# A change to a kernel

A Trainium2 kernel in Tile for eight cores. Each change is traced through the code before it is run; then its result is given, and at the end why.

## The inputs

From the reference program:

~~~python
D_MODEL = 1024
BATCH = 1
SEQ = 1024
DEPTH = 2
N_META = 16
EXPAND = 2
D_INNER = EXPAND * D_MODEL
BLOCK = 128
ROPE_THETA = 10000.0
EPS = 1e-6
NEG_INF = -1e30
MLA_HEADS = 8
MLA_Q_RANK = 384
MLA_KV_RANK = 256
MLA_NOPE = 128
MLA_ROPE = 64
MLA_QK = MLA_NOPE + MLA_ROPE
MLA_V = 128
MLA_WIDTH = MLA_HEADS * MLA_V
SWA_HEADS = 8
SWA_KV_HEADS = 2
SWA_REP = SWA_HEADS // SWA_KV_HEADS
SWA_HEAD_DIM = 128
SWA_WINDOW = 128
SWA_WIDTH = SWA_HEADS * SWA_HEAD_DIM
SWA_KV_WIDTH = SWA_KV_HEADS * SWA_HEAD_DIM
LRU_WIDTH = D_INNER
LRU_BLOCKS = 16
LRU_BLOCK_DIM = LRU_WIDTH // LRU_BLOCKS
LRU_C = 8.0
CONV_WIDTH = 4
CONV_PAD_LEFT = 2
CONV_PAD_RIGHT = 1
EVEN_SPLITS = (MLA_Q_RANK, MLA_KV_RANK, MLA_ROPE, SWA_WIDTH, SWA_KV_WIDTH, SWA_KV_WIDTH, D_INNER)
EVEN_IN = MLA_Q_RANK + MLA_KV_RANK + MLA_ROPE + SWA_WIDTH + 2 * SWA_KV_WIDTH + D_INNER
ODD_SPLITS = (LRU_WIDTH, D_INNER)
ODD_IN = LRU_WIDTH + D_INNER
N_EVEN = (DEPTH + 1) // 2
N_ODD = DEPTH // 2
~~~

The reference program's inputs, by name, type and shape, before any split over the cores:

~~~text
x: bfloat16 [1, 1024, 1024]
meta_tokens: bfloat16 [16, 1024]
norm_g: bfloat16 [2, 1024]
even_w_in: bfloat16 [1, 1024, 4288]
mla_g_q_lat: bfloat16 [1, 384]
mla_g_kv_lat: bfloat16 [1, 256]
mla_w_uq: bfloat16 [1, 384, 8, 192]
mla_w_ukv: bfloat16 [1, 256, 8, 256]
mla_g_qn: bfloat16 [1, 192]
mla_g_kn: bfloat16 [1, 192]
swa_g_qn: bfloat16 [1, 128]
swa_g_kn: bfloat16 [1, 128]
swa_sink: bfloat16 [1, 8]
even_w_out: bfloat16 [1, 2048, 1024]
odd_w_in: bfloat16 [1, 1024, 4096]
lru_conv_w: bfloat16 [1, 4, 2048]
lru_conv_b: bfloat16 [1, 2048]
lru_w_a: bfloat16 [1, 2, 16, 128, 128]
lru_b_a: bfloat16 [1, 2, 2048]
lru_w_x: bfloat16 [1, 2, 16, 128, 128]
lru_b_x: bfloat16 [1, 2, 2048]
lru_lambda: bfloat16 [1, 2, 2048]
odd_w_out: bfloat16 [1, 2048, 1024]
~~~

## The kernel

This version passes the check below. Parts that the changes do not touch are left out, as marked.

~~~python
import numpy as np
import concourse.bass as bass
from concourse import mybir
from concourse.replica_groups import PhysicalAddress, get_dma_mask_from_physical, logical_to_physical_core_id
BF = mybir.dt.bfloat16
FP = mybir.dt.float32
HF = mybir.dt.float16
ACT = mybir.ActivationFunctionType
ALU = mybir.AluOpType
AX = mybir.AxisListType
W8 = ("core_a", "core_b", "hbm")
GROUPS = [list(range(8))]
T = 1040
EPS = 1e-6
def input_shard_spec():
    return {
        "x": (None, W8, None),
        "mla_w_uq": (None, None, W8, None),
        "mla_w_ukv": (None, None, W8, None),
        "swa_sink": (None, W8),
        "lru_conv_w": (None, None, W8),
        "lru_conv_b": (None, W8),
# ... lines 23 to 30 left out
    def cs(dim):
        inv = (10000.0 ** (-np.arange(0, dim, 2, dtype=np.float32) / dim)).astype(np.float32)
        ang = pos[:, None] * inv[None, :]
        return np.cos(ang).astype(np.float32).T, np.sin(ang).astype(np.float32).T
# ... lines 35 to 69 left out
def kernel(tc, ins, outs):
    nc = tc.nc
    import contextlib
    te, ve, se, gp, sy = nc.tensor, nc.vector, nc.scalar, nc.gpsimd, nc.sync
# ... lines 74 to 79 left out
    def after(dma, ins_):
        tc.add_manual_dep(
            dma.ins, ins_.ins.name,
            mybir.DependencyInfo(mybir.DependencyClass.Sync, mybir.DependencyReason.DATA), reason="pace")
    LNEXP = "natural_log_exp_and_others"
    with contextlib.ExitStack() as es:
        cst = es.enter_context(tc.sbuf_pool(name="cst", bufs=1))
        esp = contextlib.ExitStack()
        psS = esp.enter_context(tc.tile_pool(name="psS", bufs=1, space=bass.MemoryType.PSUM))
        esa = contextlib.ExitStack()
        psA = esa.enter_context(tc.tile_pool(name="psA", bufs=1, space=bass.MemoryType.PSUM))
        def ph(shape=(128, 512), dt=FP, name="h"):
            return psA.tile(list(shape), dt, name=name, tag="h", bufs=6)
        def psw(shape, dt=FP, name="sw"):
            return psS.tile(shape, dt, name=name, tag="sw", bufs=1)
        def psm(shape, dt=FP, name="sm"):
            return psS.tile(shape, dt, name=name, tag="sm", bufs=1)
        es0 = contextlib.ExitStack()
        p0 = es0.enter_context(tc.sbuf_pool(name="p0", bufs=1))
        E = mybir.EngineType
        esm = contextlib.ExitStack()
        esm.enter_context(tc.manual_schedule(engines={E.PE, E.Activation, E.DVE}))
        R_, M_ = slice(0, 1024), slice(1024, 1040)
# ... lines 103 to 105 left out
        xt = cst.tile([128, 1024], BF, name="xt")
        xm = p0.tile([16, 1024], BF, name="xm", tag="th", bufs=2)
        xm2 = cst.tile([2, 1024], BF, name="xm2")
        con = cst.tile([128, con_np.shape[1]], BF, name="con")
        rowsg = cst.tile([16, 128], BF, name="rowsg")
        rows0 = cst.tile([32, 128], BF, name="rows0")
        rows1 = cst.tile([64, 128], BF, name="rows1")
        g0b = p0.tile([128, 1024], BF, name="g0b", tag="qraw")
        wrm = p0.tile([128, 512], BF, name="wrm", tag="warm")
        ve.memset(wrm[:], 0.0)
        ve.memset(rows0[:], 0.0)
        epsc = cst.tile([128, 1], FP, name="epsc")
        ve.memset(epsc[:], EPS)
        epsc2 = cst.tile([1, 1], FP, name="epsc2")
        gp.memset(rows1[:], 0.0)
        sy.dma_start(out=xt[:], in_=ins["x"][0])
        se.dma_start(out=xm[:], in_=ins["meta_tokens"][:, :])
        sy.dma_start(out=con[:, 0:576], in_=con_d[:, 0:576])
        se.dma_start(out=g0b[:], in_=ins["norm_g"][0:1, :].to_broadcast([128, 1024]))
        conh0 = con[:, 0:320].bitcast(HF)
        identh, onesh, perm64 = conh0[:, 0:128], conh0[:, 128:256], conh0[:, 256:320]
        identb, onesb = con[:, 320:448], con[:, 448:576]
# ... lines 128 to 131 left out
        GQL, GKL, GKR, SGK, SGQ = 0, 3, 5, 6, 7
        GQN, GQR, GKN = 0, 1, 2
        CW, CB, BA, BX, LAM = 4, 12, 14, 18, 22
        def row0(r, src, n=1, w=128):
            se.dma_start(out=rows0[r:r + n, 0:w], in_=src)
        def row1(r, src, n=1, lo=0, hi=128):
            sy.dma_start(out=rows1[r:r + n, lo:hi], in_=src)
        w_sp = p0.tile([128, 8, 1216], BF, name="w_sp", tag="A")
# ... lines 140 to 143 left out
        w_q = p0.tile([128, 8, 128], BF, name="w_q")
# ... lines 145 to 150 left out
        town = p0.tile([128, 4, 144], HF, name="town")
        sy.dma_start(out=town[:], in_=own_d[bass.ds(pid, 1)].rearrange("o p a f -> (o p) a f"))
        wps = ph(name="wps")
        def warm(n):
            for _ in range(n):
                te.matmul(wps[:], wrm[:, 0:128], wrm[:], start=True, stop=True)
        warm(14)
        def rstd(out, in_, d, tmp):
            p = in_.shape[0]
            se.activation(tmp, in_, ACT.Ln, bias=epsc[0:p, :], scale=1.0 / d)
            se.activation(out, tmp, ACT.Exp, scale=-0.5)
        zst = p0.tile([128, 1], FP, name="zst")
        zr = p0.tile([128, 1], FP, name="zr")
        zl = p0.tile([128, 1], FP, name="zl")
        mst = p0.tile([16, 1], FP, name="mst")
        mrs = p0.tile([16, 1], FP, name="mrs")
        mls = p0.tile([16, 1], FP, name="mls")
        junk = p0.tile([128, 1024], BF, name="junk", tag="mpt", bufs=3)
        junk2 = p0.tile([16, 1024], BF, name="junk2", tag="th", bufs=2)
# ... lines 170 to 174 left out
        zt = p0.tile([128, 1024], HF, name="zt", tag="mpt", bufs=3)
        zsend = p0.tile([128, 8, 128], HF, name="zsend")
        zc = p0.tile([128, 8, 144], HF, name="zc")
# ... lines 178 to 190 left out
        zall = p0.tile([128, 8, 8, 128], HF, name="zall")
        pace = p0.tile([1, 8], FP, name="pace")
        paced = []
        def nosync(a, b):
            tc.add_manual_dep(a.ins, b.ins.name,
                              mybir.DependencyInfo(mybir.DependencyClass.NoSync, mybir.DependencyReason.DATA),
                              reason="issue order")
        def gate_dma(trig):
            n = len(paced)
            m = gp.memset(pace[:, n:n + 1], 0.0)
            nosync(m, trig)
            paced.append(m)
            return m
        def coll(o, i, stream, **kw):
            with tc.collective(replica_groups=GROUPS, shared_outs=[o], sems=1, stream=stream) as cc:
                inc = cc.remote_dma_broadcast_einops(o, i, remote_sem=cc.sems[0], **kw)
                cc.wait_inc(cc.sems[0], inc, acquire=[o])
                return cc.last_trigger
        coll(zall[:], zsend[:], "s0", repeat="R p k f -> S p R k f")
        zm = p0.tile([16, 1024], HF, name="zm", tag="th", bufs=2)
# ... lines 211 to 215 left out
        def ld(o, i, a=None):
            d_ = sy.dma_start(out=o, in_=i)
            after(d_, zcopy if a is None else a)
        wuq = p0.tile([128, 3, 192], BF, name="wuq")
        ld(wuq[:], ins["mla_w_uq"][0, :, 0, :].rearrange("(k p) e -> p k e", p=128))
        wukv = p0.tile([128, 2, 256], BF, name="wukv")
        ld(wukv[:], ins["mla_w_ukv"][0, :, 0, :].rearrange("(k p) e -> p k e", p=128))
        ld(con[:, 576:], con_d[:, 576:])
        w_g = p0.tile([128, 8, 2, 128], BF, name="w_g", tag="wg")
# ... lines 225 to 237 left out
        sink = p0.tile([128, 1], BF, name="sink")
        sy.dma_start(out=sink[:], in_=ins["swa_sink"][0:1, 0:1].to_broadcast([128, 1]))
        SCQ, SKV, SKP, NA = 0, 384, 640, 768
        SKS, SVS, NB = 0, 256, 512
        sndA = p0.tile([128, NA], HF, name="sndA")
        sndB = p0.tile([128, NB], HF, name="sndB")
        met = p0.tile([128, 8, 16], HF, name="met")
        kp2 = p0.tile([128, 2, 144], HF, name="kp2")
        cols0 = cst.tile([128, 32], FP, name="cols0")
# ... lines 247 to 250 left out
        for col, nb in ((0, 3), (384, 2)):
            lp = ph([128, nb, 144], name="lp")
            lps.append(lp)
            for b in range(nb):
                for k in range(8):
                    te.matmul(lp[:, b], w_sp[:, k, col + b * 128:col + b * 128 + 128], zc[:, k],
                              start=k == 0, stop=k == 7)
            sq = p0.tile([128, nb, 144], BF, name="sq%d" % nb)
# ... lines 259 to 261 left out
        for k in range(8):
            te.matmul(pp[:], w_sp[:, k, 640:704], zc[:, k], start=k == 0, stop=k == 7)
        lst = [ph((128, 144), name="lst")[:] for _ in range(2)]
        rs = p0.tile([128, 2, 144], FP, name="lrs")
        rl = p0.tile([128, 2, 144], FP, name="lrl")
        def lat_stats(i, nb, dim):
            for b in range(nb):
                te.matmul(lst[i], onesb, lps[2 * i + 1][:, b], start=b == 0, stop=b == nb - 1)
            rstd(rs[:, i], lst[i], dim, rl[:, i])
        def lat_out(i, nb, off, mb):
            lp = lps[2 * i]
            r3 = rs[:, i:i + 1]
            ve.tensor_tensor(sndA[:, off:off + nb * 128].rearrange("p (b f) -> p b f", b=nb), lp[:, :, 0:128],
                             r3[:, :, 0:128].to_broadcast([128, nb, 128]), ALU.mult)
            return ve.tensor_tensor(met[:, mb:mb + nb], lp[:, :, 128:144],
                                    r3[:, :, 128:144].to_broadcast([128, nb, 16]), ALU.mult)
        lat_stats(0, 3, 384.0)
        psq = p0.tile([64, 144], BF, name="psq")
        se.activation(psq[:], pp[:], ACT.Square)
        lat_stats(1, 2, 256.0)
        pab = p0.tile([64, 2, 144], HF, name="pab")
        for q in range(2):
            ve.scalar_tensor_tensor(pab[:, q], pp[:], cols0[0:64, GKR:GKR + 1], town[0:64, 2 + q], ALU.mult, ALU.mult)
        pst = psw([128, 2, 144], name="pst")
        te.matmul(pst[:, 0], onesb[0:64, :], psq[:], start=True, stop=True)
        te.matmul(pst[0:64, 1], identh[0:64, 0:64], pab[:, 0], start=True, stop=False)
        te.matmul(pst[0:64, 1], perm64[0:64, :], pab[:, 1], start=False, stop=True)
        lat_out(0, 3, SCQ, 0)
# ... lines 290 to 296 left out
        latA = p0.tile([128, 8, NA], HF, name="latA")
        acopy = gate_dma(coll(latA[:], sndA[:], "s1", repeat="R p f -> S p R f"))
        ld(w_sp[:, :, 704:1216], win[:, :, 1728:2240], acopy)
        tab = p0.tile([128, 3, T], HF, name="tab", tag="C")
        ld(tab[:], tab_d[:, :, :], acopy)
        wuf = p0.tile([128, 3, 256], HF, name="wuf")
        wkf = p0.tile([128, 2, 256], HF, name="wkf")
# ... lines 304 to 311 left out
        gs = p0.tile([128, 2, T], HF, name="gs")
        CS = (slice(0, 512), slice(512, 1024))
        def gate(m, c, alloc, act=False):
            gb = alloc((128, 512), name="gb")
            for k in range(8):
                te.matmul(gb[:], w_g[:, k, m], zall[:, 4 * c:4 * c + 4, k, :], start=k == 0, stop=k == 7)
            (se.copy if act else ve.tensor_copy)(gs[:, m, CS[c]], gb[:])
        def gate_meta():
            gm = ph([128, 2, 16], name="gm")
            for m in range(2):
                for k in range(8):
                    te.matmul(gm[:, m], w_g[:, k, m], zc[:, k, 128:144], start=k == 0, stop=k == 7)
            ve.tensor_copy(gs[:, :, M_], gm[:])
        def silu(m):
            th = p0.tile([128, T], HF, name="thg", tag="th", bufs=2)
            se.activation(th[:], gs[:, m], ACT.Tanh, scale=0.5)
            ve.tensor_scalar(th[:], th[:], 1.0, 0.5, ALU.add, ALU.mult)
            ve.tensor_tensor(gs[:, m], th[:], gs[:, m], ALU.mult)
        sqq = p0.tile([128, T], BF, name="sqq", tag="th", bufs=2)
        qraw = p0.tile([128, T], HF, name="qraw", tag="qraw")
        qm = psm([128, 16], name="qm")
        for c in range(2):
            qb = ph(name="qb")
            for k in range(8):
                te.matmul(qb[:], w_q[:, k], zall[:, 4 * c:4 * c + 4, k, :], start=k == 0, stop=k == 7)
            se.activation(sqq[:, CS[c]], qb[:], ACT.Square)
            ve.tensor_scalar(qraw[:, CS[c]], qb[:], cols0[:, SGQ:SGQ + 1], None, ALU.mult)
        for k in range(8):
            te.matmul(qm[:], w_q[:, k], zc[:, k, 128:144], start=k == 0, stop=k == 7)
        se.activation(sqq[:, M_], qm[:], ACT.Square)
        ve.tensor_scalar(qraw[:, M_], qm[:], cols0[:, SGQ:SGQ + 1], None, ALU.mult)
        gate(1, 0, ph)
        gate(1, 1, ph, True)
        gate_meta()
        mq = ph([128, 3, 16], name="mq")
        def uqm(i, co):
            for k in range(3):
                te.matmul(mq[:, i], wuf[:, k, co:co + 128], met[:, k], start=k == 0, stop=k == 2)
        uqm(0, 0)
        uqm(1, 128)
        sq8 = p0.tile([128, 2, 16], BF, name="sq8")
        se.activation(sq8[:, 0], mq[:, 0], ACT.Square)
        se.activation(sq8[0:64, 1], mq[0:64, 1], ACT.Square)
        te.matmul(mq[:, 2], onesb, sq8[:, 0], start=True, stop=False)
        te.matmul(mq[:, 2], onesb[0:64, :], sq8[0:64, 1], start=False, stop=True)
        rs8 = p0.tile([128, 16], FP, name="rs8")
        rl8 = p0.tile([128, 16], FP, name="rl8")
        rstd(rs8[:], mq[:, 2], 192.0, rl8[:])
        ve.tensor_scalar(rs8[:], rs8[:], 192.0 ** -0.5, None, ALU.mult)
        def qstats(out, sqs, tiles=(8, 0, 1, 2, 3, 4, 5, 6, 7, 9)):
            for t in tiles:
                n, c, lo = (128, 8, 0) if t == 8 else (16, 8, 1024) if t == 9 else (128, t, t * 128)
                for i, (s_, pr) in enumerate(sqs):
                    te.matmul(out[0:n, c:c + 1], s_[0:pr, lo:lo + n], onesb[0:pr, 0:1],
                              start=i == 0, stop=i == len(sqs) - 1)
        def qscale(nsc, sc, ss, d):
            tmp = p0.tile(list(ss.shape), FP, name="qsl", tag="qsl", bufs=2)
            rstd(sc[:], ss[:], float(d), tmp[:])
            ve.tensor_scalar(nsc[:], sc[:], -float(d) ** -0.5, None, ALU.mult)
            ve.tensor_scalar(sc[:], sc[:], float(d) ** -0.5, None, ALU.mult)
        ssq = psw([128, 9], name="ssq")
        qstats(ssq, [(sqq, 128)])
        scq = p0.tile([128, 9], FP, name="scq")
        nscq = p0.tile([128, 9], FP, name="nscq")
        qscale(nscq, scq, ssq, 128)
        cols = cst.tile([128, 64], FP, name="cols")
        rps1 = psw([128, 64], BF, name="rps1")
        te.transpose(rps1[:], rows1[:], identb[0:64, 0:64])
        ve.tensor_copy(cols[:], rps1[:])
        mm_ = psm([128, 5, 16], name="mm_")
        ksq = p0.tile([128, T], BF, name="ksq", tag="sqt", bufs=2)
        rkb = p0.tile([128, T], FP, name="rkb", tag="D")
        k1T = p0.tile([128, T], HF, name="k1T")
        k2T = p0.tile([128, T], HF, name="k2T")
        q1T = p0.tile([128, T], HF, name="q1T")
        q2T = p0.tile([128, T], HF, name="q2T")
        sq1 = p0.tile([128, T], BF, name="sq1", tag="sqt", bufs=2)
        sq2 = p0.tile([128, T], BF, name="sq2", tag="th", bufs=2)
        tmg = p0.tile([128, T], HF, name="tmg")
        t_i = gp.tensor_scalar(tmg[:], tab[:, 2], cols[:, GQR:GQR + 1], 1.0, ALU.mult, ALU.mult)
        qab = p0.tile([128, 2, T], HF, name="qab")
        for q in range(2):
# ... lines 394 to 396 left out
        for c in range(2):
            kk = ph(name="k1p")
            k1p.append(kk)
            for k in range(2):
# ... lines 401 to 407 left out
        def uq(co, c):
            pb = ph(name="uq")
            for k in range(3):
                te.matmul(pb[:], wuf[:, k, co:co + 128],
                          latA[:, 4 * c:4 * c + 4, k * 128:k * 128 + 128], start=k == 0, stop=k == 2)
            return pb
        def q1(c):
            p_ = uq(0, c)
            ve.tensor_scalar(q1T[:, CS[c]], p_[:], cols[:, GQN:GQN + 1], None, ALU.mult)
            return p_
        def q2(c):
            p_ = uq(128, c)
            ve.tensor_tensor(q2T[:, CS[c]], p_[:], tmg[:, CS[c]], ALU.mult)
            se.activation(sq2[0:64, CS[c]], p_[0:64], ACT.Square)
        q10 = q1(0)
        for c in range(2):
            rk_ = ph(name="rkp")
            te.matmul(rk_[:], onesb, ksq[:, CS[c]], start=True, stop=False)
            te.matmul(rk_[:], selh, latA[:, 4 * c:4 * c + 4, SKP:SKP + 128], start=False, stop=True)
            se.activation(rkb[:, CS[c]], rk_[:], ACT.Ln, bias=epsc[:], scale=1.0 / 192)
        te.matmul(mm_[:, 4], onesb, ksq[:, M_], start=True, stop=False)
        te.matmul(mm_[:, 4], selh, met[:, 5], start=False, stop=True)
        se.activation(rkb[:, M_], mm_[:, 4], ACT.Ln, bias=epsc[:], scale=1.0 / 192)
        se.activation(sq1[:, CS[0]], q10[:], ACT.Square)
        spl = cst.tile([128, 4], FP, name="spl")
        ab = cst.tile([128, 4], FP, name="ab")
        bh = cst.tile([128, 8], FP, name="bh")
        ve.tensor_scalar(spl[:], cols[:, LAM:LAM + 4], -1.0, None, ALU.mult)
        ve.tensor_tensor(ab[:], spl[:], cols[:, LAM:LAM + 4], ALU.max)
        ve.scalar_tensor_tensor(q1T[:, M_], mq[:, 0], cols[:, GQN:GQN + 1], rs8[:], ALU.mult, ALU.mult)
        q8b = p0.tile([128, 16], FP, name="q8b")
        ve.tensor_tensor(q8b[:], mq[:, 1], rs8[:], ALU.mult)
        se.activation(ab[:], ab[:], ACT.Exp, scale=-1.0)
        se.activation(ab[:], ab[:], ACT.Ln, bias=1.0)
        kp = psw([128, 2, 144], name="kp")
        for b in range(2):
            for k in range(8):
                te.matmul(kp[:, b], w_sp[:, k, 704 + b * 128:704 + b * 128 + 128], zc[:, k],
                          start=k == 0, stop=k == 7)
        for c in range(2):
            se.activation(rkb[:, CS[c]], rkb[:, CS[c]], ACT.Exp, scale=-0.5)
        se.activation(rkb[:, M_], rkb[:, M_], ACT.Exp, scale=-0.5)
        sqk = p0.tile([128, 2, 144], BF, name="sqk")
        se.activation(sqk[:], kp[:], ACT.Square)
        q11 = q1(1)
        kst = ph([128, 2, 144], name="kst")
        te.matmul(kst[:], onesb, sqk[:], start=True, stop=True)
        for c in range(2):
            k2 = ph(name="k2p")
            k2p.append(k2)
            te.matmul(k2[:], duph, latA[:, 4 * c:4 * c + 4, SKP:SKP + 128], start=True, stop=True)
        krs = p0.tile([128, 2, 144], FP, name="krs")
        krl = p0.tile([128, 2, 144], FP, name="krl")
        rstd(krs[:], kst[:], 128.0, krl[:])
        se.activation(sq1[:, CS[1]], q11[:], ACT.Square)
        for c in range(2):
            ve.scalar_tensor_tensor(k1T[:, CS[c]], k1p[c][:], cols[:, GKN:GKN + 1], rkb[:, CS[c]], ALU.mult, ALU.mult)
        ve.scalar_tensor_tensor(k1T[:, M_], mm_[:, 2], cols[:, GKN:GKN + 1], rkb[:, M_], ALU.mult, ALU.mult)
        ve.tensor_tensor(k2T[:, M_], mm_[:, 3], rkb[:, M_], ALU.mult)
        np1 = ph([128, 256], name="np1")
        for k in range(8):
            te.matmul(np1[:], zc[:, k, 0:128], w_sp[:, k, 960:1216], start=k == 0, stop=k == 7)
        kn_ = p0.tile([128, 2, 144], HF, name="kn_")
        ve.scalar_tensor_tensor(kn_[:], kp[:], cols0[:, SGK:SGK + 1], krs[:], ALU.mult, ALU.mult)
        kab = p0.tile([128, 2, 2, 144], HF, name="kab")
# ... lines 473 to 476 left out
        q2(0)
        kro = psw([128, 2, 144], name="kro")
        te.matmul(kro[:], identh, kab[:, 0], start=True, stop=False)
        te.matmul(kro[:], permh, kab[:, 1], start=False, stop=True)
        ve.tensor_copy(sndB[:, SKS:SKS + 256].rearrange("p (b f) -> p b f", b=2), kro[:, :, 0:128])
        latB = p0.tile([128, 8, NB], HF, name="latB")
# ... lines 483 to 486 left out
        vv = p0.tile([128, 9, 128], HF, name="vv")
        for t0 in (0, 4, 8):
            nt = 4 if t0 < 8 else 1
            n = 128 if t0 < 8 else 16
            vp = ph([128, 4, 128], name="vp")
            for t in range(t0, t0 + nt):
                for k in range(2):
# ... lines 494 to 496 left out
        ve.tensor_copy(met[:, 6:8], kro[:, :, 128:144])
        ssm = ph([128, 8], name="ssm")
        qstats(ssm, [(sq1, 128), (sq2, 64)], range(8))
        scm = p0.tile([128, 8], FP, name="scm")
        nscm = p0.tile([128, 8], FP, name="nscm")
        qscale(nscm, scm, ssm, 192)
        w0 = cst.tile([128, 16, 1024], BF, name="w0")
# ... lines 504 to 506 left out
        w1r = cst.tile([128, 8, 4, 128], BF, name="w1r")
# ... lines 508 to 510 left out
        wlr = cst.tile([128, 2, 2, 2, 128], BF, name="wlr")
# ... lines 512 to 514 left out
        w1f = w1r.bitcast(HF) if hasattr(w1r, "bitcast") else w1r[:].bitcast(HF)
        ld(xm2[:], ins["meta_tokens"][bass.ds(pid * 2, 2), :], kcopy)
        se.preload_act_table(ACT.Tanh)
        ksT = p0.tile([128, T], HF, name="ksT")
        vsw = p0.tile([128, 8, 128], HF, name="vsw")
        vsmw = p0.tile([16, 128], HF, name="vsmw")
        def kv_swa():
            ve.tensor_copy(ksT[:, R_].rearrange("p (r f) -> p r f", r=8), latB[:, :, bass.ds(g4 * 128 + SKS, 128)])
            ve.tensor_copy(ksT[:, M_], met[:, bass.ds(g4 + 6, 1), :].rearrange("p a f -> p (a f)"))
            ve.tensor_copy(vsw[:], latB[:, :, bass.ds(g4 * 128 + SVS, 128)])
            ve.tensor_copy(vsmw[:], vsm[:, bass.ds(g4 * 128, 128)])
        nsink = p0.tile([128, 1], FP, name="nsink")
        ve.tensor_scalar(nsink[:], sink[:], -1.0, None, ALU.mult)
        ys = [cst.tile([128, 8, 130], BF, name="ys%d" % m) for m in range(2)]
        snm = p0.tile([128, 9], FP, name="snm")
        sl_ = p0.tile([128, 9], FP, name="sl_")
        gp.memset(snm[:], 0.0)
        gp.memset(sl_[:], 0.5)
        smr = p0.tile([128, 9], FP, name="smr")
        ssk = p0.tile([128, 9], FP, name="ssk")
        slv = p0.tile([128, 9], FP, name="slv")
        onec = p0.tile([128, 1], FP, name="onec")
        gp.memset(onec[:], -1.0)
        sinkf = p0.tile([128, 1], FP, name="sinkf")
        ve.tensor_copy(sinkf[:], sink[:])
        st = {}
        def kbs_of(t):
            if t == 8:
                return [(0, 0)], 0, 144, 128
            if 0 < t < 7:
                return [(0, t - 1), (128, t + 1), (256, t)], 0, 400, 384
            return [(128, 1 if t == 0 else 6), (256, t)], 128, 400, 384
        def swa_s(t):
            n = 128 if t < 8 else 16
            tc0 = t * 128
            qt = qsT[:, tc0:tc0 + n]
            sc = psw([128, 400], name="sc")
            st["sc", t] = sc
            if t == 8:
                te.matmul(sc[0:n, 0:128], qt, ksT[:, 0:128], start=True, stop=False)
                te.matmul(sc[0:n, 0:128], identb[0:16, 0:16], masks[0:16, 256:384], start=False, stop=True)
                te.matmul(sc[0:n, 128:144], qt, ksT[:, M_], start=True, stop=True)
            else:
                if 0 < t < 7:
                    te.matmul(sc[:, 0:256], qt,
                              ksT[:, R_].rearrange("p (b f) -> p b f", f=128)[:, t - 1:t + 2:2, :],
                              start=True, stop=False)
                    te.matmul(sc[:, 0:256], identb, masks[:, 0:256], start=False, stop=True)
                else:
                    kb = 1 if t == 0 else 6
                    mo = 128 if t == 0 else 0
                    te.matmul(sc[:, 128:256], qt, ksT[:, kb * 128:kb * 128 + 128], start=True, stop=False)
                    te.matmul(sc[:, 128:256], identb, masks[:, mo:mo + 128], start=False, stop=True)
                te.matmul(sc[:, 256:384], qt, ksT[:, tc0:tc0 + 128], start=True, stop=True)
                te.matmul(sc[:, 384:400], qt, ksT[:, M_], start=True, stop=True)
        def swa_max(t):
            n = 128 if t < 8 else 16
            _, lo, hi, _ = kbs_of(t)
            ve.tensor_reduce(smr[0:n, t:t + 1], st["sc", t][0:n, lo:hi], AX.X, ALU.max)
            ve.tensor_scalar(snm[0:n, t:t + 1], smr[0:n, t:t + 1], nscq[0:n, t:t + 1], nsink[0:n, :], ALU.mult, ALU.min)
        def swa_exp(t):
            n = 128 if t < 8 else 16
            _, lo, hi, _ = kbs_of(t)
            pt = p0.tile([128, 400], HF, name="spt", tag="spt", bufs=2)
            st["pt", t] = pt
            se.activation(pt[0:n, lo:hi], st["sc", t][0:n, lo:hi], ACT.Exp, bias=snm[0:n, t:t + 1],
                          scale=scq[0:n, t:t + 1], accum_out=sl_[0:n, t:t + 1])
            se.activation(ssk[0:n, t:t + 1], snm[0:n, t:t + 1], ACT.Exp, bias=sinkf[0:n, :])
        def swa_norm(t):
            n = 128 if t < 8 else 16
            _, lo, hi, _ = kbs_of(t)
            c_ = slice(t, t + 1)
            pt = st["pt", t]
            eng = gp if t < 7 else ve
            eng.tensor_tensor(slv[0:n, c_], sl_[0:n, c_], ssk[0:n, c_], ALU.add)
            if t < 7:
                gp.tensor_tensor(slv[0:n, c_], slv[0:n, c_], onec[0:n, :], ALU.pow)
            else:
                ve.reciprocal(slv[0:n, c_], slv[0:n, c_])
            eng.tensor_scalar(pt[0:n, lo:hi], pt[0:n, lo:hi], slv[0:n, c_], 1.0, ALU.mult, ALU.mult)
        def swa_tr(t):
# ... lines 596 to 601 left out
            for i, (co, kb) in enumerate(kbs):
                te.transpose(ptp[:, i, 0:n], pt[0:n, co:co + 128], identh[0:n, 0:n])
            te.transpose(ptp[0:16, 3, 0:n], pt[0:n, mcol:mcol + 16], identh[0:n, 0:n])
            pts = p0.tile([128, 4, 128], HF, name="pts", tag="pts", bufs=2)
            st["pts", t] = pts
            se.copy(pts[:, 0:nk, 0:n], ptp[:, 0:nk, 0:n])
            se.copy(pts[0:16, 3, 0:n], ptp[0:16, 3, 0:n])
        def swa_pv(t):
# ... lines 610 to 616 left out
            if t < 8:
                ve.tensor_tensor(ys[1][:, t, 0:128], op_[:, 0:128], gs[:, 1, t * 128:t * 128 + 128], ALU.mult)
            else:
                ve.tensor_tensor(ys[1][:, :, 128:130], op_[:, 0:16].rearrange("p (s f) -> p s f", s=8),
                                 gs[:, 1, M_].rearrange("p (s f) -> p s f", s=8), ALU.mult)
        sms = p0.tile([128, 8, 16], FP, name="sms")
        mxm = p0.tile([128, 8], FP, name="mxm")
        mxr = p0.tile([128, 8], FP, name="mxr")
        nmx = p0.tile([128, 8], FP, name="nmx")
        lsum = p0.tile([128, 3, 8], FP, name="lsum")
        pT = p0.tile([128, 9, T], HF, name="pT", tag="A")
        gp.memset(nmx[:], 0.0)
        gp.memset(lsum[:], 0.5)
        def mla_meta():
            smm = pmid([128, 8, 16], name="smm")
            for t in range(8):
                te.matmul(smm[:, t], q1T[:, t * 128:t * 128 + 128], k1T[:, M_], start=True, stop=False)
                te.matmul(smm[:, t], q2T[:, t * 128:t * 128 + 128], k2T[:, M_], start=False, stop=True)
            ve.tensor_reduce(mxm[:], smm[:], AX.X, ALU.max)
            ve.tensor_tensor(sms[:], smm[:], scm[:].unsqueeze(2).to_broadcast([128, 8, 16]), ALU.mult)
        m8 = {}
        def m8_s():
            t8 = m8["t"] = psm([128, 512], name="t8")
            s8 = m8["s"] = t8[:, 0:144].rearrange("p (b f) -> p b f", b=9)
            for kb in range(9):
                ks_, n = (slice(kb * 128, kb * 128 + 128), 128) if kb < 8 else (M_, 16)
                te.matmul(s8[0:n, kb], k1T[:, ks_], q1T[:, M_], start=kb == 0, stop=False, skip_group_check=True)
                te.matmul(s8[0:n, kb], k2T[:, ks_], q2T[:, M_], start=False, stop=False, skip_group_check=True)
        def m8_max():
            r8 = p0.tile([128, 16], BF, name="r8")
            ve.tensor_reduce(r8[:], m8["s"][:, 0:8].rearrange("p b f -> p f b"), AX.X, ALU.max)
            ve.tensor_tensor(r8[0:16], r8[0:16], m8["s"][0:16, 8], ALU.max)
            rt = psw([16, 128], BF, name="rt")
            te.transpose(rt[0:16, :], r8[:], identb)
            x8 = p0.tile([16, 1], FP, name="x8")
            ve.tensor_reduce(x8[:], rt[0:16, :], AX.X, ALU.max)
            d8 = p0.tile([16, 16], BF, name="d8")
            ve.tensor_scalar(d8[:], identb[0:16, 0:16], x8[:], -1.0, ALU.mult, ALU.mult)
            te.matmul(m8["s"][:, 0:8], onesb[0:16, :], d8[:].unsqueeze(1).to_broadcast([16, 8, 16]),
                      start=False, stop=True, skip_group_check=True)
            te.matmul(m8["s"][0:16, 8], onesb[0:16, 0:16], d8[:], start=False, stop=True, skip_group_check=True)
        def m8_exp():
            se.activation(pT[:, 0:8, M_], m8["s"][:, 0:8], ACT.Exp)
            se.activation(pT[0:16, 8, M_], m8["s"][0:16, 8], ACT.Exp)
        def m8_pv():
            o8 = m8["t"][:, 256:288].rearrange("p (b f) -> p b f", b=2)
            for kb in range(9):
                n = 128 if kb < 8 else 16
                te.matmul(o8[:, 0], vv[0:n, kb], pT[0:n, kb, M_], start=kb == 0, stop=kb == 8, skip_group_check=True)
            for kb in range(9):
                n = 128 if kb < 8 else 16
                te.matmul(o8[:, 1], onesb[0:n, :], pT[0:n, kb, M_], start=kb == 0, stop=kb == 8, skip_group_check=True)
            l8 = p0.tile([128, 16], FP, name="l8")
            ve.reciprocal(l8[:], o8[:, 1])
            y8 = m8["y"] = p0.tile([128, 16], FP, name="y8")
            ve.tensor_tensor(y8[:], o8[:, 0], l8[:], ALU.mult)
        def m8_y():
            ve.tensor_tensor(ys[0][:, :, 128:130], m8["y"][:].rearrange("p (s f) -> p s f", s=8),
                             gs[:, 0, M_].rearrange("p (s f) -> p s f", s=8), ALU.mult)
        def mla_s(t):
            n = 128 if t < 8 else 16
            ts_ = slice(t * 128, t * 128 + n)
            sb_ = pbig("ms")
            st["sb", t] = sb_
            for c in range(2):
                te.matmul(sb_[0:n, CS[c]], q1T[:, ts_], k1T[:, CS[c]], start=True, stop=False)
            for c in range(2):
                te.matmul(sb_[0:n, CS[c]], q2T[:, ts_], k2T[:, CS[c]], start=False, stop=True)
        def mla_max(t):
            n = 128 if t < 8 else 16
            ve.tensor_reduce(mxr[0:n, t:t + 1], st["sb", t][0:n], AX.X, ALU.max)
            ve.scalar_tensor_tensor(nmx[0:n, t:t + 1], mxr[0:n, t:t + 1], mxm[0:n, t:t + 1], nscm[0:n, t:t + 1],
                                    ALU.max, ALU.mult)
        def mla_exp(t):
            n = 128 if t < 8 else 16
            pt = p0.tile([128, T], HF, name="mpt", tag="mpt", bufs=3)
            st["mpt", t] = pt
            se.activation(pt[0:n, R_], st["sb", t][0:n], ACT.Exp, bias=nmx[0:n, t:t + 1], scale=scm[0:n, t:t + 1],
                          accum_out=lsum[0:n, 0, t:t + 1])
            se.activation(pt[0:n, M_], sms[0:n, t], ACT.Exp, bias=nmx[0:n, t:t + 1], accum_out=lsum[0:n, 1, t:t + 1])
        def mla_tr(t):
            n = 128 if t < 8 else 16
            ts_ = slice(t * 128, t * 128 + n)
            tp = pmid([128, 8, 128], HF, name="mtp")
            for kb in range(8):
                te.transpose(tp[:, kb, 0:n], st["mpt", t][0:n, kb * 128:kb * 128 + 128], identh[0:n, 0:n])
            ve.tensor_copy(pT[:, 0:8, ts_], tp[:, :, 0:n])
        def mla_norm(t, eng):
            n = 128 if t < 8 else 16
            c_ = slice(t, t + 1)
            pt = st["mpt", t]
            eng.tensor_tensor(lsum[0:n, 2, c_], lsum[0:n, 0, c_], lsum[0:n, 1, c_], ALU.add)
            if eng is ve:
                ve.reciprocal(lsum[0:n, 2, c_], lsum[0:n, 2, c_])
            else:
                gp.tensor_tensor(lsum[0:n, 2, c_], lsum[0:n, 2, c_], onec[0:n, :], ALU.pow)
            eng.tensor_scalar(pt[0:n], pt[0:n], lsum[0:n, 2, c_], 1.0, ALU.mult, ALU.mult)
        def grp_b(t0):
            cs_ = slice(t0 * 128, t0 * 128 + 256)
            tpm = pmid([16, 4, 128], HF, name="tpm")
            for t in range(t0, t0 + 2):
                te.transpose(tpm[:, t - t0], st["mpt", t][:, M_], identh)
            ve.tensor_copy(pT[0:16, 8, cs_].rearrange("p (a f) -> p a f", a=2), tpm[:, 0:2])
        def grp_c(t0):
            cs_ = slice(t0 * 128, t0 * 128 + 256)
            op_ = pmid([128, 256], name="opm")
            for kb in range(8):
                te.matmul(op_[:], vv[:, kb], pT[:, kb, cs_], start=kb == 0, stop=False)
            te.matmul(op_[:], vv[0:16, 8], pT[0:16, 8, cs_], start=False, stop=True)
            ve.tensor_tensor(ys[0][:, t0:t0 + 2, 0:128], op_[:].rearrange("p (s f) -> p s f", s=2),
                             gs[:, 0, cs_].rearrange("p (s f) -> p s f", s=2), ALU.mult)
        hps = [None] * 3
        HK = ((0, 3), (3, 3), (6, 2))
        def out_res(g):
            k0, nk = HK[g]
            hp = hps[g]
            first = True
            for k in range(k0, k0 + nk):
                ds_ = slice(k * 128, k * 128 + 128)
                te.matmul(hp[:, k - k0, 0:128], xt[:, ds_], identb, start=first, stop=False, skip_group_check=True)
                first = False
                te.matmul(hp[:, k - k0, 128:130], xm2[:, ds_], identb[0:2, 0:2], start=False, stop=False, skip_group_check=True)
        def out_part(g, m):
            k0, nk = HK[g]
            hp = hps[g]
            for k in range(k0, k0 + nk):
                ds_ = slice(k * 128, k * 128 + 128)
                for r in range(8):
                    te.matmul(hp[:, k - k0], w0[:, m * 8 + r, ds_], yr[m][:, r],
                              start=False, stop=m == 1 and r == 7, skip_group_check=True)
        yr = [cst.tile([128, 8, 130], BF, name="yr%d" % m) for m in range(2)]
        esa.close()
        esb = contextlib.ExitStack()
        psB = esb.enter_context(tc.tile_pool(name="psB", bufs=1, space=bass.MemoryType.PSUM))
        def pbig(name):
            return psB.tile([128, 1024], FP, name=name, tag="big", bufs=2)
        def pmid(shape, dt=FP, name="mid"):
            return psB.tile(shape, dt, name=name, tag="mid", bufs=2)
        hpb = []
        def fill(n):
            for _ in range(n):
                te.matmul(hpb[-1][:, 512:1024], w0[:, 0, 0:128], w0[:, 0, 0:512], start=True, stop=True)
        mla_meta()
        mla_s(0)
        m8_s()
        mla_max(0)
        mla_s(1)
        vmT = pmid([128, 2, 16], name="vmT")
        for b in range(2):
            for k in range(8):
                te.matmul(vmT[:, b], w_sp[:, k, 960 + b * 128:1088 + b * 128], zc[:, k, 128:144], start=k == 0, stop=k == 7)
        vmc = p0.tile([128, 2, 16], HF, name="vmc")
        ve.tensor_copy(vmc[:], vmT[:])
        silu(1)
        mla_exp(0)
        m8_max()
        mla_max(1)
        m8_exp()
        qsT = p0.tile([128, T], HF, name="qsT", tag="qraw")
        for c in range(2):
            qrb = pmid([128, 512], name="qrb")
            te.matmul(qrb[:], identh, qab[:, 0, CS[c]], start=True, stop=False)
            te.matmul(qrb[:], permh, qab[:, 1, CS[c]], start=False, stop=True)
            se.copy(qsT[:, CS[c]], qrb[:])
        qrm = pmid([128, 16], name="qrm")
        te.matmul(qrm[:], identh, qab[:, 0, M_], start=True, stop=False)
        te.matmul(qrm[:], permh, qab[:, 1, M_], start=False, stop=True)
        se.copy(qsT[:, M_], qrm[:])
        vm2 = pmid([16, 2, 128], HF, name="vm2")
        for b in range(2):
            te.transpose(vm2[:, b], vmc[:, b], identh)
        vsm = p0.tile([16, 256], HF, name="vsm")
        ve.tensor_copy(vsm[:].rearrange("p (b f) -> p b f", b=2), vm2[:])
        colsg = cst.tile([128, 16], FP, name="colsg")
        rpsg = psw([128, 16], BF, name="rpsg")
        te.transpose(rpsg[:], rowsg[:], identb[0:16, 0:16])
        ve.tensor_copy(colsg[:], rpsg[:])
        mla_norm(0, ve)
        kv_swa()
        m8_pv()
        ve.scalar_tensor_tensor(spl[:], spl[:], 0.0, ab[:], ALU.max, ALU.add)
        ve.tensor_scalar(spl[:], spl[:], -4.0, None, ALU.mult)
        ve.tensor_scalar(bh[:], cols[:, BA:BA + 8], 0.5, None, ALU.mult)
        cdg = cst.tile([128, 8, 128], HF, name="cdg")
        for i in range(8):
            gp.tensor_scalar(cdg[:, i], identh, cols[:, CW + i:CW + i + 1], 1.0, ALU.mult, ALU.mult)
        for i in range(10):
            a, b = i, i - 1
            if a < 9:
                swa_s(a)
                swa_max(a)
            if i < 7:
                mla_exp(i + 1)
            if i == 2:
                silu(0)
                m8_y()
            if i < 6:
                mla_s(i + 2)
                mla_max(i + 2)
            if i < 7:
                mla_norm(i + 1, gp if i < 6 else ve)
            if a < 9:
                swa_exp(a)
# ... lines 820 to 828 left out
                hps[i - 7] = hpb[i - 7][:, 0:390].rearrange("p (k f) -> p k f", k=3)
                out_res(i - 7)
            if i >= 7:
                fill(2)
            if i < 2:
                gate(0, i, pmid)
            if i in (1, 3, 5, 7):
                grp_b(i - 1)
            elif i in (2, 4, 6, 8):
                grp_c(i - 2)
            if i == 8:
                coll(yr[0][:], ys[0][:], "s1", rearrange="R p S f -> S p R f")
            if b >= 0:
# ... lines 842 to 844 left out
        for k in range(8):
            f_i = gp.tensor_scalar(w1f[:, k], w1r[:, k], colsg[:, G1 + k:G1 + k + 1], 1.0, ALU.mult, ALU.mult)
            nosync(f_i, fold_after)
        hps[2] = pmid([128, 3, 130], name="hp2")
        out_res(2)
        for g in range(3):
# ... lines 851 to 854 left out
        hT = p1.tile([128, 8, 130], FP, name="hT")
        hsq = p1.tile([128, 8, 130], BF, name="hsq")
# ... lines 857 to 861 left out
        for k in range(8):
            te.matmul(hss[:], onesb, hsq[:, k], start=k == 0, stop=k == 7)
        fill(22)
        hrs = p1.tile([128, 130], FP, name="hrs")
        hrl = p1.tile([128, 130], FP, name="hrl")
        rstd(hrs[:], hss[:], 1024.0, hrl[:])
        z1s = [p1.tile([128, 4, 130], HF, name="z1s%d" % h) for h in range(2)]
        z1 = [p1.tile([128, 8, 4, 130], HF, name="z1_%d" % h, tag="z1_%d" % h) for h in range(2)]
        for h in range(2):
            ve.tensor_tensor(z1s[h][:], hT[:, 4 * h:4 * h + 4], hrs[:].unsqueeze(1).to_broadcast([128, 4, 130]), ALU.mult)
            trig_z1 = coll(z1[h][:], z1s[h][:], "s%d" % (2 + h), repeat="R p k f -> S p R k f")
        se.preload_act_table(ACT.Tanh)
        hhi = p1.tile([128, 8, 128], BF, name="hhi")
        hlo = p1.tile([128, 8, 128], BF, name="hlo")
# ... lines 876 to 880 left out
        w2 = p1.tile([128, 16, 1024], BF, name="w2")
# ... lines 882 to 886 left out
        psC = es.enter_context(tc.tile_pool(name="psC", bufs=1, space=bass.MemoryType.PSUM))
        def b3(name, slot):
            return psC.tile([128, 1536], FP, name=name, tag="b3" + slot, bufs=1)
        def m1(name, shape=(128, 512)):
            return psC.tile(list(shape), FP, name=name, tag="m1", bufs=2)
        CH = ((0, 512), (512, 1024))
        us = [p1.tile([128, T + 3], HF, name="u%d" % j) for j in range(2)]
        xcs = [p1.tile([128, T], HF, name="xc%d" % j) for j in range(2)]
# ... lines 895 to 901 left out
        def u_mm(o, b, h, c):
            for k in range(4):
                zz = z1[h][:, 4 * c:4 * c + 4, k, 0:128] if c < 2 else z1[h][:, :, k, 128:130]
                te.matmul(o, w1f[:, 4 * h + k, b], zz, start=h == 0 and k == 0, stop=h == 1 and k == 3)
        def u_metas():
            for j in range(2):
                for h in range(2):
                    u_mm(um[:, 16 * j:16 * j + 16], j, h, 2)
            for j in range(2):
                se.copy(us[j][:, 2:18], um[:, 16 * j:16 * j + 16])
        def u0_out(c):
            se.copy(us[0][:, 18 + 512 * c:530 + 512 * c], u0s[c])
        def u1_out():
            ve.tensor_copy(us[1][:, 18:1042], up1[:, 0:1024])
        def conv(j, mid=None):
            for c0, c1 in CH + ((1024, 1040),):
                o = m1("cb", (128, c1 - c0))
                for tp_ in range(4):
                    te.matmul(o[:], cdg[:, tp_ * 2 + j], us[j][:, c0 + tp_:c1 + tp_], start=tp_ == 0, stop=tp_ == 3)
                ve.tensor_scalar(xcs[j][:, c0:c1], o[:], cols[:, CB + j:CB + j + 1], None, ALU.add)
                if mid and c0 == 512:
                    mid()
        rbs, ths, as_, hds = {}, {}, {}, {}
        def ri(j, d, q, slot):
            rb = b3("rb", slot)
            for c0, c1 in CH + ((1024, 1040),):
                te.matmul(rb[:, c0:c1], wlr[:, q, d, j], xcs[j][:, c0:c1], start=True, stop=True)
            rbs[j, d, q] = rb
        def ri_th(j, d, q):
            rb = rbs[j, d, q]
            th = p1.tile([128, T], HF, name="thl", tag="thl%d" % q, bufs=2)
            bc = bh[:, q * 4 + d * 2 + j:q * 4 + d * 2 + j + 1]
            se.activation(th[:], rb[:, 0:T], ACT.Tanh, bias=bc, scale=0.5)
            ths[j, d, q] = th
        def a_exp(j, d):
            sc_ = spl[:, d * 2 + j:d * 2 + j + 1]
            a = p1.tile([128, T], FP, name="a", tag="a", bufs=3)
            se.activation(a[:], ths[j, d, 0][:], ACT.Exp, bias=sc_, scale=sc_)
            as_[j, d] = [a]
        t1_i = []
        def t1_(j, d):
            th = ths[j, d, 1]
            t1 = p1.tile([128, T], HF, name="t1", tag="t1", bufs=3)
            gp.tensor_scalar(th[:], th[:], 1.0, 1.0, ALU.add, ALU.mult)
            t1_i.append(gp.tensor_tensor(t1[:], th[:], xcs[j][:], ALU.mult))
            as_[j, d, "t"] = t1
        def a_sq(j, d):
            a = as_[j, d][0]
            ve.tensor_scalar(a[:], a[:], 1.0, None, ALU.min)
            a2 = p1.tile([128, T], FP, name="a2", tag="a2", bufs=3)
            ve.tensor_tensor(a2[:], a[:], a[:], ALU.mult)
            as_[j, d].append(a2)
        def sqrt_(j, d):
            s = p1.tile([128, T], HF, name="s", tag="s", bufs=3)
            se.activation(s[:], as_[j, d][1][:], ACT.Sqrt, bias=0.0625, scale=-0.0625)
            as_[j, d].append(s)
        def scan(j, d):
            a, _, s = as_[j, d]
            bb = p1.tile([128, T], HF, name="bb", tag="bb", bufs=2)
            ve.tensor_tensor(bb[:], as_[j, d, "t"][:], s[:], ALU.mult)
            h_ = p1.tile([128, T], HF, name="h_", tag="h%d" % d, bufs=2)
            if d == 0:
                ve.tensor_tensor_scan(h_[:], a[:], bb[:], 0.0, ALU.mult, ALU.add)
            else:
                ve.tensor_tensor_scan(h_[:, ::-1], a[:, ::-1], bb[:, ::-1], 0.0, ALU.mult, ALU.add)
            hds[j, d] = h_
        ggs = [p1.tile([128, 1024], HF, name="gg%d" % j) for j in range(2)]
        gps, gth = {}, {}
        def g1_mm(j, c):
            pb = gps[j, c] = m1("g1")
            for h in range(2):
                u_mm(pb[:], 2 + j, h, c)
        def g1_th(j, c):
            th = gth[j, c] = p1.tile([128, 512], HF, name="thg", tag="thg", bufs=2)
            se.activation(th[:], gps[j, c][:], ACT.Tanh, scale=0.5)
        def g1_out(j, c):
            ve.scalar_tensor_tensor(ggs[j][:, 512 * c:512 * c + 512], gth[j, c][:], 1.0, gps[j, c][:], ALU.add, ALU.mult)
        y1s = [p1.tile([128, 8, 128], BF, name="y1s%d" % j) for j in range(2)]
        y1r = [p1.tile([128, 8, 128], BF, name="y1r%d" % j) for j in range(2)]
        def ysend(j):
            hs = p1.tile([128, 1024], HF, name="hs", tag="hs", bufs=1)
            ve.tensor_tensor(hs[:], hds[j, 0][:, 16:], hds[j, 1][:, 16:], ALU.add)
            ve.tensor_tensor(y1s[j][:], hs[:].rearrange("p (s f) -> p s f", s=8),
                             ggs[j][:].rearrange("p (s f) -> p s f", s=8), ALU.mult)
            coll(y1r[j][:], y1s[j][:], "s%d" % j, rearrange="R p S f -> S p R f")
# ... lines 987 to 1053 left out
        def fpart(q, j):
            for r in range(8):
                te.matmul(fps[q][:, 0:256], y1r[j][:, r], w2[:, 2 * r + j, q * 256:q * 256 + 256], start=False,
                          stop=j == 1 and r == 7, skip_group_check=True)
# ... lines 1058 to 1062 left out
        fin = p1.tile([128, 4, 256], BF, name="fin")
        fall = [p1.tile([128, 8, 256], BF, name="fall%d" % q, tag=("z1_0", "z1_1", "a2", "a2")[q],
# ... lines 1065 to 1092 left out
~~~

## The check

Each version is built for the chip and then run in the instruction-level simulator with its race detector on. The run must end, and the outputs must be finite and agree with the reference within bounds. A version can fail by a data race, a semaphore race, a deadlock, NaN or inf, wrong values, a read of memory that it has not written, or a refusal by the build. The simulator fills memory that was never written with NaN and refuses most reads of bytes that still belong to an earlier tile. Tile gives a tile its slot at its first write; tiles of one tag take their slots in the order in which the code first writes them, while other ready work may be reordered; a deadlock over slots is found when the kernel is built.

## Change 1, to the kernel above

~~~diff
--- before.py
+++ after.py
@@ -322,9 +322,12 @@
                 for k in range(8):
                     te.matmul(gm[:, m], w_g[:, k, m], zc[:, k, 128:144], start=k == 0, stop=k == 7)
             ve.tensor_copy(gs[:, :, M_], gm[:])
+        sth = {}
+        def silu_th(m):
+            th = sth[m] = p0.tile([128, T], HF, name="thg", tag="th", bufs=2)
+            se.activation(th[:], gs[:, m], ACT.Tanh, scale=0.5)
         def silu(m):
-            th = p0.tile([128, T], HF, name="thg", tag="th", bufs=2)
-            se.activation(th[:], gs[:, m], ACT.Tanh, scale=0.5)
+            th = sth[m]
             ve.tensor_scalar(th[:], th[:], 1.0, 0.5, ALU.add, ALU.mult)
             ve.tensor_tensor(gs[:, m], th[:], gs[:, m], ALU.mult)
         sqq = p0.tile([128, T], BF, name="sqq", tag="th", bufs=2)
@@ -341,8 +344,6 @@
         se.activation(sqq[:, M_], qm[:], ACT.Square)
         ve.tensor_scalar(qraw[:, M_], qm[:], cols0[:, SGQ:SGQ + 1], None, ALU.mult)
         gate(1, 0, ph)
-        gate(1, 1, ph, True)
-        gate_meta()
         mq = ph([128, 3, 16], name="mq")
         def uqm(i, co):
             for k in range(3):
@@ -352,12 +353,6 @@
         sq8 = p0.tile([128, 2, 16], BF, name="sq8")
         se.activation(sq8[:, 0], mq[:, 0], ACT.Square)
         se.activation(sq8[0:64, 1], mq[0:64, 1], ACT.Square)
-        te.matmul(mq[:, 2], onesb, sq8[:, 0], start=True, stop=False)
-        te.matmul(mq[:, 2], onesb[0:64, :], sq8[0:64, 1], start=False, stop=True)
-        rs8 = p0.tile([128, 16], FP, name="rs8")
-        rl8 = p0.tile([128, 16], FP, name="rl8")
-        rstd(rs8[:], mq[:, 2], 192.0, rl8[:])
-        ve.tensor_scalar(rs8[:], rs8[:], 192.0 ** -0.5, None, ALU.mult)
         def qstats(out, sqs, tiles=(8, 0, 1, 2, 3, 4, 5, 6, 7, 9)):
             for t in tiles:
                 n, c, lo = (128, 8, 0) if t == 8 else (16, 8, 1024) if t == 9 else (128, t, t * 128)
@@ -374,6 +369,14 @@
         scq = p0.tile([128, 9], FP, name="scq")
         nscq = p0.tile([128, 9], FP, name="nscq")
         qscale(nscq, scq, ssq, 128)
+        gate(1, 1, ph, True)
+        te.matmul(mq[:, 2], onesb, sq8[:, 0], start=True, stop=False)
+        te.matmul(mq[:, 2], onesb[0:64, :], sq8[0:64, 1], start=False, stop=True)
+        rs8 = p0.tile([128, 16], FP, name="rs8")
+        rl8 = p0.tile([128, 16], FP, name="rl8")
+        rstd(rs8[:], mq[:, 2], 192.0, rl8[:])
+        ve.tensor_scalar(rs8[:], rs8[:], 192.0 ** -0.5, None, ALU.mult)
+        gate_meta()
         cols = cst.tile([128, 64], FP, name="cols")
         rps1 = psw([128, 64], BF, name="rps1")
         te.transpose(rps1[:], rows1[:], identb[0:64, 0:64])
@@ -518,9 +521,10 @@
         ksT = p0.tile([128, T], HF, name="ksT")
         vsw = p0.tile([128, 8, 128], HF, name="vsw")
         vsmw = p0.tile([16, 128], HF, name="vsmw")
-        def kv_swa():
+        def k_swa():
             ve.tensor_copy(ksT[:, R_].rearrange("p (r f) -> p r f", r=8), latB[:, :, bass.ds(g4 * 128 + SKS, 128)])
             ve.tensor_copy(ksT[:, M_], met[:, bass.ds(g4 + 6, 1), :].rearrange("p a f -> p (a f)"))
+        def v_swa():
             ve.tensor_copy(vsw[:], latB[:, :, bass.ds(g4 * 128 + SVS, 128)])
             ve.tensor_copy(vsmw[:], vsm[:, bass.ds(g4 * 128, 128)])
         nsink = p0.tile([128, 1], FP, name="nsink")
@@ -646,7 +650,10 @@
             r8 = p0.tile([128, 16], BF, name="r8")
             ve.tensor_reduce(r8[:], m8["s"][:, 0:8].rearrange("p b f -> p f b"), AX.X, ALU.max)
             ve.tensor_tensor(r8[0:16], r8[0:16], m8["s"][0:16, 8], ALU.max)
-            rt = psw([16, 128], BF, name="rt")
+            m8["r"] = r8
+        def m8_sub():
+            r8 = m8["r"]
+            rt = pmid([16, 128], BF, name="rt")
             te.transpose(rt[0:16, :], r8[:], identb)
             x8 = p0.tile([16, 1], FP, name="x8")
             ve.tensor_reduce(x8[:], rt[0:16, :], AX.X, ALU.max)
@@ -756,47 +763,35 @@
         def fill(n):
             for _ in range(n):
                 te.matmul(hpb[-1][:, 512:1024], w0[:, 0, 0:128], w0[:, 0, 0:512], start=True, stop=True)
+        silu_th(1)
         mla_meta()
         mla_s(0)
-        m8_s()
-        mla_max(0)
-        mla_s(1)
-        vmT = pmid([128, 2, 16], name="vmT")
-        for b in range(2):
-            for k in range(8):
-                te.matmul(vmT[:, b], w_sp[:, k, 960 + b * 128:1088 + b * 128], zc[:, k, 128:144], start=k == 0, stop=k == 7)
-        vmc = p0.tile([128, 2, 16], HF, name="vmc")
-        ve.tensor_copy(vmc[:], vmT[:])
-        silu(1)
-        mla_exp(0)
-        m8_max()
-        mla_max(1)
-        m8_exp()
         qsT = p0.tile([128, T], HF, name="qsT", tag="qraw")
         for c in range(2):
             qrb = pmid([128, 512], name="qrb")
             te.matmul(qrb[:], identh, qab[:, 0, CS[c]], start=True, stop=False)
             te.matmul(qrb[:], permh, qab[:, 1, CS[c]], start=False, stop=True)
             se.copy(qsT[:, CS[c]], qrb[:])
+        mla_s(1)
         qrm = pmid([128, 16], name="qrm")
         te.matmul(qrm[:], identh, qab[:, 0, M_], start=True, stop=False)
         te.matmul(qrm[:], permh, qab[:, 1, M_], start=False, stop=True)
         se.copy(qsT[:, M_], qrm[:])
-        vm2 = pmid([16, 2, 128], HF, name="vm2")
+        mla_max(0)
+        k_swa()
+        mla_exp(0)
+        m8_s()
+        vmT = pmid([128, 2, 16], name="vmT")
         for b in range(2):
-            te.transpose(vm2[:, b], vmc[:, b], identh)
+            for k in range(8):
+                te.matmul(vmT[:, b], w_sp[:, k, 960 + b * 128:1088 + b * 128], zc[:, k, 128:144], start=k == 0, stop=k == 7)
+        mla_max(1)
+        m8_max()
+        vmc = p0.tile([128, 2, 16], HF, name="vmc")
+        ve.tensor_copy(vmc[:], vmT[:])
+        mla_norm(0, ve)
         vsm = p0.tile([16, 256], HF, name="vsm")
-        ve.tensor_copy(vsm[:].rearrange("p (b f) -> p b f", b=2), vm2[:])
         colsg = cst.tile([128, 16], FP, name="colsg")
-        rpsg = psw([128, 16], BF, name="rpsg")
-        te.transpose(rpsg[:], rowsg[:], identb[0:16, 0:16])
-        ve.tensor_copy(colsg[:], rpsg[:])
-        mla_norm(0, ve)
-        kv_swa()
-        m8_pv()
-        ve.scalar_tensor_tensor(spl[:], spl[:], 0.0, ab[:], ALU.max, ALU.add)
-        ve.tensor_scalar(spl[:], spl[:], -4.0, None, ALU.mult)
-        ve.tensor_scalar(bh[:], cols[:, BA:BA + 8], 0.5, None, ALU.mult)
         cdg = cst.tile([128, 8, 128], HF, name="cdg")
         for i in range(8):
             gp.tensor_scalar(cdg[:, i], identh, cols[:, CW + i:CW + i + 1], 1.0, ALU.mult, ALU.mult)
@@ -807,7 +802,11 @@
                 swa_max(a)
             if i < 7:
                 mla_exp(i + 1)
+            if i == 0:
+                m8_sub()
+                m8_exp()
             if i == 2:
+                silu_th(0)
                 silu(0)
                 m8_y()
             if i < 6:
@@ -832,6 +831,20 @@
                 fill(2)
             if i < 2:
                 gate(0, i, pmid)
+            if i == 0:
+                vm2 = pmid([16, 2, 128], HF, name="vm2")
+                for k in range(2):
+                    te.transpose(vm2[:, k], vmc[:, k], identh)
+                ve.tensor_copy(vsm[:].rearrange("p (b f) -> p b f", b=2), vm2[:])
+                v_swa()
+                silu(1)
+                rpsg = pmid([128, 16], BF, name="rpsg")
+                te.transpose(rpsg[:], rowsg[:], identb[0:16, 0:16])
+                ve.tensor_copy(colsg[:], rpsg[:])
+                m8_pv()
+                ve.scalar_tensor_tensor(spl[:], spl[:], 0.0, ab[:], ALU.max, ALU.add)
+                ve.tensor_scalar(spl[:], spl[:], -4.0, None, ALU.mult)
+                ve.tensor_scalar(bh[:], cols[:, BA:BA + 8], 0.5, None, ALU.mult)
             if i in (1, 3, 5, 7):
                 grp_b(i - 1)
             elif i in (2, 4, 6, 8):
~~~

### Trace

1. Hunks, in order.
 - (a) `silu` splits: `silu_th(m)` writes a `th` tile (p0, tag "th", 2 slots), and `silu(m)` takes it from `sth`.
 - (b) `gate(1, 1, ph, True)`, `gate_meta()`, the `mq[:, 2]` sums and `rs8` move below `qscale(nscq, scq, ssq, 128)`. This touches tag "h" (6 banks).
 - (c) `kv_swa` splits into `k_swa` (ksT) and `v_swa` (vsw, vsmw).
 - (d) `m8_max` ends at r8. `m8_sub` does the transpose and subtraction, with `rt` moved from "sw" to "mid".
 - (e) The prologue is reordered: qsT goes before `m8_s`, and vm2, rpsg, `m8_pv` and the spl/bh ops leave it.
 - (f) Loop: `m8_sub` and `m8_exp` at i=0; `silu_th(0)` at i=2.
 - (g) Loop: a block at i=0 after `gate(0, 0, pmid)` with vm2, `v_swa`, `silu(1)`, rpsg ("sw" to "mid"), `m8_pv`, spl, bh.

2. Hunk (a): is the "th" order safe? The printed first writes run ..., sqq, sq2, thg(1), thg(0). The last printed reader of sqq is `qstats(ssq, ...)`, and of sq2 it is `qstats(ssm, ...)`; both precede `silu_th(1)` in the text. thg(1) can take the slot of sqq. thg(0) is first written at i=2, with sq2 released. `silu(1)` ends its use of thg(1) at i=0. No third live tile arises.

3. Does the Tanh see all of gs[:, 1]? `se.activation(th[:], gs[:, m], ...)` reads 1040 columns. Columns 0–511 come from `gate(1, 0, ph)`, 512–1023 from `gate(1, 1, ph, True)`, and 1024–1039 from `gate_meta()`. All three stay above `silu_th(1)`. For m=0, `gate(0, i, pmid)` writes at i=0 and 1, and `silu_th(0)` comes at i=2. Both reads are covered.

4. Hunk (b): could the "h" order starve? First writes are now qb0, qb1, gb(1,0), mq, gb(1,1), gm. The qb tiles leave after the Square and qraw reads, and gb(1,0) after its copy; all of these precede `gate(1, 1)`. mq lives to `ve.tensor_tensor(q8b[:], mq[:, 1], rs8[:], ...)`. Later live tiles are mq, k1p0, k1p1, q10, rk0, rk1, which is six. By q11 the rk tiles have been read, by ACT's Ln, and q8b precedes q11's next DVE user. Then k1p0, k1p1, q11, kst, k2p0, k2p1 make six. Lines 401–407 are left out, but the set live there is no larger than before, as mq, gb(1,1) and gm all existed already.

5. Does `mq[:, 2]` with start=True spoil mq[:, 0:2]? The Trainium skill's PSUM page says first_mm clears only written bits over the bank, not data. The uqm groups ended with `stop=k == 2`, so nothing later adds to them, and the values stand. sq8 is fully written where read ([:, 0] and [0:64, 1]). rs8 is written before `q1T[:, M_]` uses it.

6. ssq now precedes gate(1,1) on PE. Its inputs are the Squares of qb0, qb1 and qm, which sit earlier on ACT than the gate copy. PE waits for ACT there, and ACT waits for nothing that lies later on PE.

7. Hunks (c) and (e): who writes what `swa_s(0)` reads? `k_swa()` writes ksT[:, R_] and ksT[:, M_] from latB and met[:, 6:8]. latB comes from a collective above, and met[:, 6:8] from `ve.tensor_copy(met[:, 6:8], kro[...])`. qsT gets both halves and M_ from three `se.copy`. Its tag "qraw" passes from qraw once qab's producers have read it; those lines are left out, but they stand above the prologue.

8. Prologue "mid" slots (2): smm=m0, qrb0=m1. qrb1 needs m0, freed by the DVE `sms` product of `mla_meta`. qrm needs m1, freed by the first se.copy. vmT needs m0, freed by the second. DVE's `mla_meta` ops precede everything else there on DVE, and ACT's order is Tanh, copies, `mla_exp(0)`. "big": sb0 and sb1 fill the two slots. `mla_exp(0)` needs nmx[0], which `mla_max(0)` writes with mxm already set. No wait points backwards.

9. `m8_s` takes "sm" from mm_, whose printed readers (`rkb`, `k1T`, `k2T` at M_) are above. t8 now stays live to the end of the i=0 block. Does another "sm" user fall inside? At i=0, b=-1, so `if b >= 0:` bars that body. The allocations in `swa_tr` and lines 820–828 are left out; nothing printed places an "sm" tile at i=0 before `m8_pv`.

10. Hunk (d): is the accumulation into t8 still valid? `m8_s` clears at kb=0 and leaves written bits set on its columns. Between it and `m8_sub` no other matmul writes t8's bank, and rt is in a "mid" bank. So `start=False` adds the broadcast d8 as before. r8 is kept as `m8["r"]`, and rt [16,128] BF matches r8's dtype for the transpose.

11. i=0 run. PE: swa_s(0); rt (slot of qrm, freed by its copy); the d8 matmuls; mla_s(2) (sb0, freed by mla_max(0) and mla_exp(0)); gate gb; vm2; rpsg; m8_pv. DVE: swa_max(0); x8; d8; mla_max(2); gs copy; vsm copy; vsw, vsmw; silu(1); colsg; l8, y8. ACT: mla_exp(1); m8_exp; swa_exp(0). rt is freed after x8 and vmT by vmc, so gb and any left-out "mid" tile find slots; vm2 and rpsg follow tiles whose DVE evacuation stands earlier in DVE order. m8_exp waits for d8's matmuls, and m8_pv waits for m8_exp. The dependencies run forward.

12. Does the `m8_exp` write into pT clobber w_sp (tag "A", one slot)? The last printed w_sp reader is the vmT matmul, issued on PE in the prologue above `m8_exp`. pT's first write waits for that release, and the release does not depend on pT.

13. Hunk (g), data. vmc is written before vm2, vm2 before vsm, and vsm before `v_swa` reads `vsm[:, bass.ds(g4 * 128, 128)]`. The new loop variable is `k`, so b=-1 survives for the later `if b >= 0:`. vsw, vsmw and the finished gs[:, 1] first serve swa_pv at b=0, which is i=1. y8 is set at i=0 and read by `m8_y()` at i=2 after `silu(0)`. colsg, spl and bh have their printed readers after the loop.

14. Middle trip i=2: mla_exp(3) takes the third-rotation "mpt" slot from mpt0, last read by `grp_b(0)` at i=1. The additions there are only `silu_th(0)` on ACT; its input gs[:, 0] was copied by DVE at i=0, i=1 and in gate_meta. At i=9 only b=8 remains and no new code runs.

15. Legality: the new PSUM tiles rt and rpsg are 2-byte transpose outputs with unit steps and even lengths (128 and 16), read by VectorE. No GpSimd op gains a PSUM operand. No SBUF tile is added, since r8 and th are the same tiles.

16. Weighing: no fault follows from the printed lines. The riskiest change is t8 and pT living across the i=0 trip. `m8_pv()` inside `if i == 0` ends t8 before any b>=0 work, and the vmT matmuls ahead of `m8_exp` close the w_sp/pT handover. The forecast is a pass, with a small remainder for slot use in the left-out lines.

Verdict before the run: it passes the check (chance of passing: 87 in 100).

### Result

The version passed the check.

## Why change 1 passed

A near version deadlocked:

~~~text
concourse.bass_interp.DeadlockException: Deadlock detected!
Tile rt_834 (needed by I-835, InstMatmult from kernel.py::657) is waiting for a slot of tag 'sw' of pool 'psS' (bufs=1); all of that tag's slots are held by sc_824.
If the tiles on a line above must be live at the same time, raise bufs= for their tag or give some of them another tag.
Core 0, ins I-837, InstTensorReduce from kernel.py::659 deadlocked waiting for instruction I-835, InstMatmult from kernel.py::657 to complete in instruction I-837
Core 0, ins I-839, InstTensorScalarPtr from kernel.py::661 deadlocked waiting for instruction I-837, InstTensorReduce from kernel.py::659 to complete in instruction I-839
[cut]
~~~

From that version to this one:

~~~diff
--- before.py
+++ after.py
@@ -654,5 +654,5 @@
         def m8_sub():
             r8 = m8["r"]
-            rt = psw([16, 128], BF, name="rt")
+            rt = pmid([16, 128], BF, name="rt")
             te.transpose(rt[0:16, :], r8[:], identb)
             x8 = p0.tile([16, 1], FP, name="x8")
~~~

The risk is moving `m8_sub()` behind `swa_s(a)` and `swa_max(a)`. At i=0, sc holds the only slot of tag "sw" (`bufs=1`). Its last reader is `swa_exp(0)`, which comes later in the text, and under `manual_schedule` ACT issues mla_exp(1), then `m8_exp()`, then `swa_exp(0)`.

With `rt = psw(...)` a cycle closes. rt needs sc's slot, and sc's release needs `swa_exp(0)`. That stands behind `m8_exp()` on ACT. `m8_exp()` needs the d8 matmuls, whose d8 derives from x8, read from rt.

The near version's message names the first link: `rt_834` waits for tag 'sw', held by `sc_824`; then the reduce and the `InstTensorScalarPtr` wait behind the transpose. The ACT links are read from the code.

The one differing line, `rt = pmid([16, 128], BF, name="rt")`, takes rt out of that tag. Its "mid" slot was qrm's, freed by `se.copy(qsT[:, M_], qrm[:])`. In the old kernel rt was also in "sw", but `m8_max()` ran in the prologue, before any sc was written.

The deciding rule, from Tile's slot rule and the message: a slot is reusable only after its holder's last use, read or write, which must not wait on the newcomer to that slot.

On a chip. No chip run of this version is shown, and a pass in the simulator leaves that open.

The trace in hindsight. Step 11 decided it, with rt in qrm's slot and ACT order mla_exp(1), m8_exp, swa_exp(0). No step says that sc still holds "sw" there; step 10 values the "mid" bank only for keeping the accumulation intact, and step 16 calls t8 and pT the riskiest. So the reason that mattered is present but not drawn.

False: step 14, "At i=9 only b=8 remains": `if i >= 7: fill(2)` also runs at i=9. No new code runs there, so nothing changes.

Steps 4, 7, 9, 11 and 13 lean on left-out lines (k1p body, qab, `swa_tr`, lines 820–828, `swa_pv`). The pass settles their slot doubts.

To carry over. When an allocation moves into a loop body, list which tile holds its single-slot tag at that point, and check that the holder's last use does not stand, on its engine's queue, behind something needing the new tile.
